# Transformer block with two feed-forwards, recurrent and forgetting branches, memory attention

A Trainium2 kernel in Tile, and a series of changes to it. Each change is traced through the code, then its result is given.

The kernel carries 256 tokens of width 1024 through a gated feed-forward, a mixing stage with a gated recurrence and a forgetting attention, a cross-attention to memory, and a second feed-forward, keeping the residual in `xs`. Weights arrive as `[P, D]` units through `unit`, which loads `raw` by DMA and splits it into `hi` and `lo` float32r parts; TensorE forms each weight product from three float32r matmuls into PSUM. Intermediates are 4 KiB-per-partition tiles of the single tag `m4` in the `data` pool, while short statistics and scratch live in `small` and the constants in `consts`. PSUM has the tags `acc`, `mm` and `tr` with two buffers each, and VectorE and ScalarE evacuate them. Tile derives the waits between conflicting accesses from the recorded reads and writes, and a tile's slot passes on once all accesses to the tile are done.

## The inputs

The reference program's inputs, by name, type and shape:

~~~text
x: float32 [1, 256, 1024]
mem: float32 [1, 256, 1024]
ffn1_pre_g: float32 [1, 1024]
ffn1_w_in: float32 [1, 1024, 5632]
ffn1_w_down: float32 [1, 2816, 1024]
ffn1_post_g: float32 [1, 1024]
mix_pre_g: float32 [1, 1024]
w_in: float32 [1, 1024, 9224]
hg_lb_logits: float32 [2, 8, 128]
hg_norm_g: float32 [1, 1024]
fox_f_bias: float32 [1, 8]
w_branch_a: float32 [1, 1024, 1024]
w_branch_b: float32 [1, 1024, 1024]
b_gate: float32 [1, 2048]
w_out: float32 [1, 1024, 1024]
mix_post_g: float32 [1, 1024]
mem_pre_g: float32 [1, 1024]
mem_kv_g: float32 [1, 1024]
w_mq: float32 [1, 1024, 1024]
w_mkv: float32 [1, 1024, 2048]
w_mo: float32 [1, 1024, 1024]
mem_post_g: float32 [1, 1024]
ffn2_pre_g: float32 [1, 1024]
ffn2_w_in: float32 [1, 1024, 5632]
ffn2_w_down: float32 [1, 2816, 1024]
ffn2_post_g: float32 [1, 1024]
~~~

## The kernel

This version passes the check below.

~~~python
import math
from contextlib import ExitStack
import concourse.bass as bass
import concourse.tile as tile
from concourse import mybir
from concourse.masks import make_identity
from concourse._compat import with_exitstack
F32 = mybir.dt.float32
F32R = mybir.dt.float32r
I32 = mybir.dt.int32
AF = mybir.ActivationFunctionType
ALU = mybir.AluOpType
AX = mybir.AxisListType
P = 128
D = 1024
T = 256
KB = D // P
D_FF = 2816
FC = 256
NFF = D_FF // FC
EPS = 1e-6
BIG = 1e30
LEVELS = (0, 1, 2, 4, 8, 16, 32)
_ORDER = [
    ("f1_in", 4 * NFF), ("f1_dn", 2 * NFF),
    ("q_a", 8), ("f_a", 8), ("i_a", 8), ("g_a", 8), ("q_b", 8), ("k_b", 8), ("v_b", 8),
    ("f_b", 1), ("gates", 16), ("br_a", 8), ("br_b", 8), ("w_out", 8),
    ("mk", 8), ("mv", 8), ("mq", 8), ("mo", 8),
    ("f2_in", 4 * NFF), ("f2_dn", 2 * NFF),
]
_AT = {}
_n = 0
for _name, _cnt in _ORDER:
    _AT[_name] = _n
    _n += _cnt
N_UNITS = _n
@with_exitstack
def block_kernel(ctx: ExitStack, tc: tile.TileContext, wts, x_in, xT_in, mem_in, memT_in, cols, rows, fbias, masks, out):
    nc = tc.nc
    V, S, G, PE = nc.vector, nc.scalar, nc.gpsimd, nc.tensor
    cp = ctx.enter_context(tc.tile_pool(name="consts", bufs=1))
    wp = ctx.enter_context(tc.tile_pool(name="weights", bufs=4))
    mp = ctx.enter_context(tc.tile_pool(name="data", bufs=21))
    sp = ctx.enter_context(tc.tile_pool(name="small", bufs=8))
    dp = ctx.enter_context(tc.tile_pool(name="dram", bufs=1, space=bass.MemoryType.DRAM))
    pp = ctx.enter_context(tc.tile_pool(name="psum", bufs=2, space=bass.MemoryType.PSUM))
    count = [0]
    def nm(s):
        count[0] += 1
        return f"{s}_{count[0]}"
    def m4(shape, dt=F32, n="m"):
        return mp.tile(shape, dt, tag="m4", name=nm(n))
    def s1(n=1, dt=F32, name="s"):
        return sp.tile([P, n], dt, tag=f"s{n}", name=nm(name), bufs=24)
    def acc():
        return pp.tile([P, D], F32, tag="acc", name=nm("acc"), bufs=2)
    def mm():
        return pp.tile([P, 512], F32, tag="mm", name=nm("mm"), bufs=2)
    def trp():
        return pp.tile([P, 512], F32, tag="tr", name=nm("tr"), bufs=2)
    cache = {}
    def unit(name, i):
        u = _AT[name] + i
        if u not in cache:
            raw = wp.tile([P, D], F32, tag="raw", name=nm("raw"), bufs=4)
            nc.sync.dma_start(raw, wts[u])
            hi = wp.tile([P, D], F32R, tag="hi", name=nm("hi"), bufs=8)
            S.copy(hi, raw)
            lo = wp.tile([P, D], F32R, tag="lo", name=nm("lo"), bufs=8)
            V.tensor_tensor(out=lo, in0=raw, in1=hi.bitcast(F32), op=ALU.subtract)
            cache[u] = (hi, lo)
        return cache[u]
    def chunk(name, c):
        return [unit(name, 4 * c + i) for i in range(4)]
    def blk(units, kb):
        hi, lo = units[kb // 2]
        o = (kb % 2) * 512
        return hi[:, o : o + 512], lo[:, o : o + 512]
    def split(hi, lo, src):
        S.copy(hi, src)
        V.tensor_tensor(out=lo, in0=src, in1=hi.bitcast(F32), op=ALU.subtract)
    class Pair:
        def __init__(self):
            self.h = [m4([P, 4, T], F32R, "hT") for _ in range(2)]
            self.l = [m4([P, 4, T], F32R, "lT") for _ in range(2)]
        def hi(self, kb, a=0, b=T):
            return self.h[kb // 4][:, kb % 4, a:b]
        def lo(self, kb, a=0, b=T):
            return self.l[kb // 4][:, kb % 4, a:b]
    def proj_tok(ps, X, units, h):
        a, b = h * P, h * P + P
        for kb in range(KB):
            wh, wl = blk(units, kb)
            PE.matmul(ps, X.hi(kb, a, b), wh, start=(kb == 0), stop=False)
            PE.matmul(ps, X.hi(kb, a, b), wl, start=False, stop=False)
            PE.matmul(ps, X.lo(kb, a, b), wh, start=False, stop=(kb == KB - 1))
    def proj_col(ps, X, units, cb):
        a, b = cb * P, cb * P + P
        for kb in range(KB):
            wh, wl = blk(units, kb)
            PE.matmul(ps, wh[:, a:b], X.hi(kb), start=(kb == 0), stop=False)
            PE.matmul(ps, wh[:, a:b], X.lo(kb), start=False, stop=False)
            PE.matmul(ps, wl[:, a:b], X.hi(kb), start=False, stop=(kb == KB - 1))
    def proj_col2(X, units, cbs):
        ps = mm()
        for j, cb in enumerate(cbs):
            proj_col(ps[:, j * T : (j + 1) * T], X, units, cb)
        return ps.rearrange("p (c t) -> p c t", c=2)
    def bc(a, shape, dim):
        return a.unsqueeze(dim).to_broadcast(shape)
    ident = cp.tile([P, P], F32, name="ident")
    make_identity(nc, ident)
    ones = cp.tile([P, P], F32, name="ones")
    G.memset(ones, 1.0)
    cols_s = cp.tile([P, 80], F32, name="cols_s")
    S.dma_start(cols_s, cols)
    xT_s = [m4([P, 4, T], n="xT") for _ in range(2)]
    for j in range(2):
        S.dma_start(xT_s[j], xT_in[:, 4 * j : 4 * j + 4, :])
    xs = cp.tile([P, 2, D], F32, name="xs")
    for h in range(2):
        S.dma_start(xs[:, h], x_in[:, h])
    fb_s = cp.tile([8, 1], F32, name="fb_s")
    G.dma_start(fb_s, fbias)
    masks_s = cp.tile([P, len(LEVELS), 64], I32, name="masks_s")
    G.dma_start(masks_s, masks)
    junk = cp.tile([P, D], F32, name="junk")
    G_F1, G_MIX, G_MEM, G_KV, G_F2, G_HG, C_LB, C_BG = 0, 8, 16, 24, 32, 40, 48, 64
    def rstd_of(s, n, factor=1.0):
        v = s1(name="v")
        if n == 2:
            V.tensor_scalar(out=v, in0=s[:, 0:1], scalar1=s[:, 1:2], scalar2=D * EPS, op0=ALU.add, op1=ALU.add)
        else:
            V.tensor_scalar(out=v, in0=s, scalar1=D * EPS, scalar2=None, op0=ALU.add)
        y = s1(name="y")
        V.tensor_scalar(out=y.bitcast(I32), in0=v.bitcast(I32), scalar1=-0.5, scalar2=1597463007.0, op0=ALU.mult, op1=ALU.add)
        for c in (3.0, 12.0, 768.0):
            t = s1(name="t")
            V.scalar_tensor_tensor(out=t, in0=v, scalar=y, in1=y, op0=ALU.mult, op1=ALU.mult)
            y2 = s1(name="y")
            V.scalar_tensor_tensor(out=y2, in0=t, scalar=c, in1=y, op0=ALU.subtract, op1=ALU.mult)
            y = y2
        r = s1(name="rstd")
        V.tensor_scalar(out=r, in0=y, scalar1=-factor / 256.0, scalar2=None, op0=ALU.mult)
        return r
    def ssq(dst, src):
        S.activation(junk[:, : src.shape[-1]], src, AF.Square, accum_out=dst)
    def rstd_x(src):
        s = s1(name="ss")
        ssq(s, src)
        return rstd_of(s, 1)
    def row_of(r2):
        ps = trp()
        for h in range(2):
            dg = sp.tile([P, P], F32, tag="diag", name=nm("diag"), bufs=2)
            V.tensor_scalar(out=dg, in0=ident, scalar1=r2[h], scalar2=None, op0=ALU.mult)
            PE.matmul(ps[:, h * P : (h + 1) * P], ones, dg, start=True, stop=True)
        row = sp.tile([P, T], F32, tag="row", name=nm("row"), bufs=2)
        S.copy(row, ps[:, :T])
        return row
    def gain_split(X, kb, src, g, a=0, b=T):
        gs = cols_s[:, g + kb : g + kb + 1]
        S.activation(X.hi(kb, a, b), src, AF.Copy, scale=gs)
        V.scalar_tensor_tensor(out=X.lo(kb, a, b), in0=src, scalar=gs, in1=X.hi(kb, a, b).bitcast(F32), op0=ALU.mult, op1=ALU.subtract)
    def to_T(X, src, h, g):
        for q in range(2):
            ps = trp()
            for j in range(4):
                kb = 4 * q + j
                PE.transpose(ps[:, j * P : (j + 1) * P], src[:, kb * P : (kb + 1) * P], ident)
            for j in range(4):
                gain_split(X, 4 * q + j, ps[:, j * P : (j + 1) * P], g, h * P, h * P + P)
    def load_row(i):
        r = m4([P, D], n="grow")
        nc.sync.dma_start(r, rows[i].partition_broadcast(P))
        return r
    def post(ps, h, grow, factor=1.0):
        s = s1(2, name="ss2")
        for j in range(2):
            ssq(s[:, j : j + 1], ps[:, j * 512 : (j + 1) * 512])
        r = rstd_of(s, 2, factor)
        for j in range(2):
            js = slice(j * 512, (j + 1) * 512)
            t = sp.tile([P, 512], F32, tag="post", name=nm("post"), bufs=2)
            V.scalar_tensor_tensor(out=t, in0=ps[:, js], scalar=r, in1=grow[:, js], op0=ALU.mult, op1=ALU.mult)
            V.tensor_tensor(out=xs[:, h, js], in0=xs[:, h, js], in1=t, op=ALU.add)
    def ffn(w_in, w_dn, X, r2, row, n_tok, grow, finish):
        accs = [acc(), acc()]
        acts = {}
        def act_tok(c, h, act):
            ps = mm()
            proj_tok(ps, X, chunk(w_in, c), h)
            sg = sp.tile([P, FC], F32, tag="sg", name=nm("sg"), bufs=2)
            S.activation(sg, ps[:, :FC], AF.Silu, scale=r2[h])
            a = sp.tile([P, FC], F32, tag="at", name=nm("at"), bufs=2)
            V.scalar_tensor_tensor(out=a, in0=ps[:, FC:], scalar=r2[h], in1=sg, op0=ALU.mult, op1=ALU.mult)
            tr = trp()
            for j in range(2):
                PE.transpose(tr[:, j * P : (j + 1) * P], a[:, j * P : (j + 1) * P], ident)
            split(act[:, 0, :, h * P : (h + 1) * P], act[:, 1, :, h * P : (h + 1) * P], tr[:, :FC].rearrange("p (j t) -> p j t", j=2))
        def act_col(c, act):
            u = chunk(w_in, c)
            pg = proj_col2(X, u, (0, 1))
            z = m4([P, 2, 2, T], n="z")
            rb = bc(row, [P, 2, T], 1)
            V.tensor_tensor(out=z[:, 0], in0=pg, in1=rb, op=ALU.mult)
            S.activation(z[:, 0], z[:, 0], AF.Silu)
            pu = proj_col2(X, u, (2, 3))
            V.tensor_tensor(out=z[:, 1], in0=pu, in1=rb, op=ALU.mult)
            V.tensor_tensor(out=z[:, 0], in0=z[:, 0], in1=z[:, 1], op=ALU.mult)
            split(act[:, 0], act[:, 1], z[:, 0])
        def down(c, hs):
            act = acts[c]
            for h in hs:
                for j in range(2):
                    wh, wl = unit(w_dn, 2 * c + j)
                    ah = act[:, 0, j, h * P : (h + 1) * P]
                    al = act[:, 1, j, h * P : (h + 1) * P]
                    for i, (a, w) in enumerate(((ah, wh), (ah, wl), (al, wh))):
                        for n in range(2):
                            ns = slice(n * 512, (n + 1) * 512)
                            PE.matmul(accs[h][:, ns], a, w[:, ns], start=(c == 0 and j == 0 and i == 0), stop=(c == NFF - 1 and j == 1 and i == 2))
        if n_tok:
            for c in range(n_tok):
                acts[c] = m4([P, 2, 2, T], F32R, "act")
            for h in range(2):
                for c in range(n_tok):
                    act_tok(c, h, acts[c])
        for c in range(n_tok, NFF):
            acts[c] = m4([P, 2, 2, T], F32R, "act")
            act_col(c, acts[c])
            if c <= NFF - 3:
                if c == 2 and n_tok:
                    down(0, (0, 1))
                if c >= 1:
                    down(c - 1, (0, 1))
        for h in range(2):
            for c in range(NFF - 3, NFF):
                down(c, (h,))
            finish(accs[h], h, grow)
    lbv = cp.tile([P, 8], F32, name="lbv")
    olb = cp.tile([P, 8], F32, name="olb")
    l2 = cols_s[:, C_LB : C_LB + 16].rearrange("p (i h) -> p i h", i=2)
    lmx = s1(8, name="lmx")
    V.tensor_tensor(out=lmx, in0=l2[:, 0], in1=l2[:, 1], op=ALU.max)
    le = s1(16, name="le")
    V.tensor_tensor(out=le.rearrange("p (i h) -> p i h", i=2), in0=l2, in1=bc(lmx, [P, 2, 8], 1), op=ALU.subtract)
    S.activation(le, le, AF.Exp)
    lsum = s1(8, name="lsum")
    V.tensor_tensor(out=lsum, in0=le[:, 0:8], in1=le[:, 8:16], op=ALU.add)
    V.reciprocal(lsum, lsum)
    V.tensor_tensor(out=lbv, in0=le[:, 0:8], in1=lsum, op=ALU.mult)
    V.tensor_scalar(out=olb, in0=lbv, scalar1=-1.0, scalar2=1.0, op0=ALU.mult, op1=ALU.add)
    X1 = Pair()
    for kb in range(KB):
        gain_split(X1, kb, xT_s[kb // 4][:, kb % 4, :], G_F1)
    r1 = [rstd_x(xs[:, h]) for h in range(2)]
    row1 = row_of(r1)
    g1 = load_row(0)
    X2 = Pair()
    r2 = [None, None]
    def fin1(ps, h, grow):
        post(ps, h, grow, 0.5)
        to_T(X2, xs[:, h], h, G_MIX)
        r2[h] = rstd_x(xs[:, h])
    ffn("f1_in", "f1_dn", X1, r1, row1, 0, g1, fin1)
    iv = [m4([P, 2, 512], n="iv") for _ in range(2)]
    for h in range(2):
        for c in range(2):
            ps = mm()
            proj_tok(ps, X2, chunk("i_a", c), h)
            S.activation(iv[c][:, h, :], ps, AF.Copy, scale=r2[h])
    row2 = row_of(r2)
    fT, kT_, qT_ = [], [], []
    for c in range(2):
        u = chunk("f_a", c)
        f, k = m4([P, 4, T], n="f"), m4([P, 4, T], n="k")
        for j in range(2):
            js = slice(2 * j, 2 * j + 2)
            ps = proj_col2(X2, u, (2 * j, 2 * j + 1))
            V.tensor_tensor(out=f[:, js], in0=ps, in1=bc(row2, [P, 2, T], 1), op=ALU.mult)
            S.activation(f[:, js], f[:, js], AF.Sigmoid)
            for i in (2 * j, 2 * j + 1):
                hd = 4 * c + i
                V.tensor_scalar(out=f[:, i], in0=f[:, i], scalar1=olb[:, hd : hd + 1], scalar2=lbv[:, hd : hd + 1], op0=ALU.mult, op1=ALU.add)
        V.tensor_scalar(out=k, in0=f, scalar1=-1.0, scalar2=1.0, op0=ALU.mult, op1=ALU.add)
        fT.append(f)
        kT_.append(k)
    for c in range(2):
        u = chunk("q_a", c)
        q = m4([P, 4, T], n="q")
        for j in range(2):
            js = slice(2 * j, 2 * j + 2)
            ps = proj_col2(X2, u, (2 * j, 2 * j + 1))
            z = sp.tile([P, 2, T], F32, tag="z2", name=nm("z2"), bufs=2)
            V.tensor_tensor(out=z, in0=ps, in1=bc(row2, [P, 2, T], 1), op=ALU.mult)
            S.activation(q[:, js], z, AF.Sigmoid)
            V.tensor_tensor(out=q[:, js], in0=q[:, js], in1=z, op=ALU.mult)
        qT_.append(q)
    ATs, A128s = [], []
    def recur(g):
        f, K, Q = fT[g], kT_[g], qT_[g]
        Kf = K.rearrange("p h t -> p (h t)")
        Qf = Q.rearrange("p h t -> p (h t)")
        AT = m4([P, 4, 2, P], n="AT")
        aux = m4([P, D], n="aux")
        ATd = aux[:, :512].rearrange("p (a t) -> p a t", t=64)
        A128 = aux[:, 512:].rearrange("p (h t) -> p h t", h=4)
        G.memset(aux[:, :512], 0.0)
        G.memset(AT[64:128, :, :, 0:64], 0.0)
        ff = f.rearrange("p h t -> p (h t)")
        Tn = m4([P, D], n="T2")
        cur, nxt = ff, Tn
        for li, m in enumerate(LEVELS):
            ps = mm()
            for i in range(4):
                for b in range(2):
                    for c in range(2):
                        t0 = 128 * b + 64 * c
                        o = (i * 2 + b) * 64
                        PE.matmul(ps[64 * c : 64 * c + 64, o : o + 64], K[:, i, t0 : t0 + 64], Q[:, i, t0 : t0 + 64], start=True, stop=True)
            V.copy_predicated(ATd, bc(masks_s[:, li], [P, 8, 64], 1), ps.rearrange("p (a t) -> p a t", t=64))
            if m == 0:
                V.tensor_tensor(out=Q, in0=Q, in1=f, op=ALU.mult)
                continue
            n = D // (2 * m)
            Tv = cur[:, : 2 * n].rearrange("p (a i) -> p a i", i=2)
            Qv = Qf.rearrange("p (a i m) -> p a i m", i=2, m=m)[:, :, 1]
            Kv = Kf.rearrange("p (a i m) -> p a i m", i=2, m=m)[:, :, 0]
            V.tensor_tensor(out=Qv, in0=Qv, in1=bc(Tv[:, :, 0], [P, n, m], 2), op=ALU.mult)
            V.tensor_tensor(out=Kv, in0=Kv, in1=bc(Tv[:, :, 1], [P, n, m], 2), op=ALU.mult)
            V.tensor_tensor(out=nxt[:, :n], in0=Tv[:, :, 0], in1=Tv[:, :, 1], op=ALU.mult)
            cur, nxt = nxt, cur
        ATd4 = aux[:, :512].rearrange("p (h b t) -> p h b t", h=4, b=2)
        S.copy(AT[0:64, :, :, 0:64], ATd4[0:64])
        S.copy(AT[64:128, :, :, 64:128], ATd4[64:128])
        ps = mm()
        for i in range(4):
            for b in range(2):
                o = (i * 2 + b) * 64
                PE.matmul(ps[0:64, o : o + 64], K[:, i, 128 * b : 128 * b + 64], Q[:, i, 128 * b + 64 : 128 * b + 128], start=True, stop=True)
        S.copy(AT[0:64, :, :, 64:128], ps[0:64].rearrange("p (h b t) -> p h b t", h=4, b=2))
        n = D // 128
        Tv = cur[:, : 2 * n].rearrange("p (a i) -> p a i", i=2)
        Qv = Qf.rearrange("p (a i m) -> p a i m", i=2, m=64)[:, :, 1]
        Kv = Kf.rearrange("p (a i m) -> p a i m", i=2, m=64)[:, :, 0]
        V.tensor_tensor(out=Qv, in0=Qv, in1=bc(Tv[:, :, 0], [P, n, 64], 2), op=ALU.mult)
        V.tensor_tensor(out=Kv, in0=Kv, in1=bc(Tv[:, :, 1], [P, n, 64], 2), op=ALU.mult)
        ps = mm()
        for i in range(4):
            PE.matmul(ps[:, i * P : (i + 1) * P], K[:, i, 0:128], Q[:, i, 128:256], start=True, stop=True)
        S.copy(A128, ps.rearrange("p (h t) -> p h t", h=4))
        ATs.append(AT)
        A128s.append(A128)
    recur(0)
    recur(1)
    Gt = [m4([P, 2, 512], n="G") for _ in range(2)]
    for c in range(2):
        u = chunk("g_a", c)
        for h in range(2):
            ps = mm()
            proj_tok(ps, X2, u, h)
            sg = sp.tile([P, 512], F32, tag="z2", name=nm("z2"), bufs=2)
            S.activation(sg, ps, AF.Sigmoid, scale=r2[h])
            V.scalar_tensor_tensor(out=Gt[c][:, h, :], in0=ps, scalar=r2[h], in1=sg, op0=ALU.mult, op1=ALU.mult)
    kb_, qb_, vb_ = [], [], []
    for c in range(2):
        for name, lst, sc in (("k_b", kb_, 1.0), ("q_b", qb_, 1.0 / math.sqrt(128.0))):
            u = chunk(name, c)
            t = m4([P, 4, T], n=name)
            for j in range(2):
                ps = proj_col2(X2, u, (2 * j, 2 * j + 1))
                for i in range(2):
                    V.scalar_tensor_tensor(out=t[:, 2 * j + i], in0=ps[:, i], scalar=sc, in1=row2, op0=ALU.mult, op1=ALU.mult)
            lst.append(t)
        if c == 0:
            wh, wl = unit("f_b", 0)
            pf = mm()
            for kb in range(KB):
                ks = slice(kb * P, (kb + 1) * P)
                PE.matmul(pf[:, :T], wh[:, ks], X2.hi(kb), start=(kb == 0), stop=False)
                PE.matmul(pf[:, :T], wh[:, ks], X2.lo(kb), start=False, stop=False)
                PE.matmul(pf[:, :T], wl[:, ks], X2.hi(kb), start=False, stop=(kb == KB - 1))
            fz = sp.tile([8, T], F32, tag="fz", name="fz", bufs=1)
            fa = sp.tile([8, T], F32, tag="fa", name="fa", bufs=1)
            V.tensor_tensor(out=fz, in0=pf[0:8, :T], in1=row2[0:8], op=ALU.mult)
            V.tensor_scalar(out=fz, in0=fz, scalar1=fb_s, scalar2=None, op0=ALU.add)
            V.scalar_tensor_tensor(out=fa, in0=fz, scalar=-1.0, in1=fz, op0=ALU.mult, op1=ALU.max)
            S.activation(fa, fa, AF.Exp, scale=-1.0)
            S.activation(fa, fa, AF.Ln, bias=1.0)
            V.scalar_tensor_tensor(out=fa, in0=fz, scalar=0.0, in1=fa, op0=ALU.min, op1=ALU.subtract)
            cc = sp.tile([8, T], F32, tag="cc", name="cc", bufs=1)
            V.tensor_tensor_scan(out=cc, data0=ones[0:8, 0:1].to_broadcast([8, T]), data1=fa, initial=0.0, op0=ALU.mult, op1=ALU.add)
            cd = dp.tile([8, T], F32, name="cd")
            G.dma_start(cd, cc)
            cbc, cbm = [], []
            for g in range(2):
                t = m4([P, 4, T], n="cbc")
                G.dma_start(t, cd[4 * g : 4 * g + 4, :].partition_broadcast(P))
                t2 = m4([P, 4, T], n="cbm")
                G.affine_select(out=t2.rearrange("p h (b s) -> p (h b) s", b=2), in_=t.rearrange("p h (b s) -> p (h b) s", b=2), pattern=[[0, 8], [-1, P]], compare_op=ALU.is_ge, fill=BIG, base=0, channel_multiplier=1)
                cbc.append(t)
                cbm.append(t2)
            ct = s1(16, name="ct")
            pc = trp()
            for h in range(2):
                PE.transpose(pc[:, h * 8 : h * 8 + 8], cc[:, h * P : (h + 1) * P], ident[0:8, 0:8])
            V.tensor_copy(ct, pc[:, :16])
    for c in range(2):
        u = chunk("v_b", c)
        t = m4([P, 2, 512], n="v_b")
        for h in range(2):
            ps = mm()
            proj_tok(ps, X2, u, h)
            S.activation(t[:, h, :], ps, AF.Copy, scale=r2[h])
        vb_.append(t)
    OA = Pair()
    oas = []
    for h in range(2):
        ps = acc()
        for hd in range(8):
            g, i = hd // 4, hd % 4
            o = ps[:, hd * P : (hd + 1) * P]
            isl = slice(i * P, (i + 1) * P)
            PE.matmul(o, ATs[g][:, i, h, :], iv[g][:, h, isl], start=True, stop=(h == 0))
            if h == 1:
                PE.matmul(o, A128s[g][:, i, :], iv[g][:, 0, isl], start=False, stop=True)
        s = s1(2, name="ss2")
        for j in range(2):
            ssq(s[:, j : j + 1], ps[:, j * 512 : (j + 1) * 512])
        r = rstd_of(s, 2)
        oa = m4([P, D], n="oa")
        for j in range(2):
            js = slice(j * 512, (j + 1) * 512)
            V.scalar_tensor_tensor(out=oa[:, js], in0=ps[:, js], scalar=r, in1=Gt[j][:, h, :], op0=ALU.mult, op1=ALU.mult)
        oas.append(oa)
        to_T(OA, oa, h, G_HG)
    OB = Pair()
    def fox(g):
        k, q, v = kb_[g], qb_[g], vb_[g]
        cb, cm = cbc[g], cbm[g]
        pT0 = m4([P, 4, T], n="pT0")
        pT1 = sp.tile([P, 4, P], F32, tag="pT1", name=nm("pT1"), bufs=1)
        for h in range(2):
            ns = P * (h + 1)
            if h == 0:
                ps = mm()
                p = sp.tile([P, 4, P], F32, tag="p0", name=nm("p0"), bufs=1)
            else:
                ps = acc()
                p = m4([P, 4, T], n="p1")
            pv = ps.rearrange("p (i s) -> p i s", i=4)
            mx, sm = s1(4, name="mx"), s1(4, name="sm")
            for i in range(4):
                PE.matmul(pv[:, i], q[:, i, h * P : (h + 1) * P], k[:, i, :ns], start=True, stop=True)
            for i in range(4):
                c1 = ct[:, h * 8 + 4 * g + i : h * 8 + 4 * g + i + 1]
                if h == 1:
                    V.scalar_tensor_tensor(out=p[:, i, 0:P], in0=pv[:, i, 0:P], scalar=c1, in1=cb[:, i, 0:P], op0=ALU.add, op1=ALU.subtract)
                ds_ = slice(h * P, (h + 1) * P)
                V.scalar_tensor_tensor(out=p[:, i, ds_], in0=pv[:, i, ds_], scalar=c1, in1=cm[:, i, ds_], op0=ALU.add, op1=ALU.subtract)
            V.tensor_reduce(out=mx, in_=p, axis=AX.X, op=ALU.max, negate=True)
            for i in range(4):
                S.activation(p[:, i], p[:, i], AF.Exp, bias=mx[:, i : i + 1], accum_out=sm[:, i : i + 1])
            V.reciprocal(sm, sm)
            V.tensor_tensor(out=p, in0=p, in1=bc(sm, [P, 4, ns], 2), op=ALU.mult)
            for b in range(h + 1):
                tr = trp()
                for i in range(4):
                    PE.transpose(tr[:, i * P : (i + 1) * P], p[:, i, b * P : (b + 1) * P], ident)
                trv = tr.rearrange("p (i s) -> p i s", i=4)
                if b == 0:
                    S.copy(pT0[:, :, h * P : (h + 1) * P], trv)
                else:
                    V.tensor_copy(pT1, trv)
        po = acc()
        for i in range(4):
            isl = slice(i * P, (i + 1) * P)
            PE.matmul(po[:, i * T : (i + 1) * T], v[:, 0, isl], pT0[:, i], start=True, stop=False)
            PE.matmul(po[:, i * T + P : (i + 1) * T], v[:, 1, isl], pT1[:, i], start=False, stop=True)
            if i % 2 == 1:
                i2 = slice(i - 1, i + 1)
                split(OB.h[g][:, i2], OB.l[g][:, i2], po[:, (i - 1) * T : (i + 1) * T].rearrange("p (a t) -> p a t", a=2))
    fox(0)
    fox(1)
    zs = []
    for c in range(4):
        u = chunk("gates", c)
        z = m4([P, 4, T], n="zg")
        for j in range(2):
            ps = proj_col2(X2, u, (2 * j, 2 * j + 1))
            V.tensor_tensor(out=z[:, 2 * j : 2 * j + 2], in0=ps, in1=bc(row2, [P, 2, T], 1), op=ALU.mult)
        zs.append(z)
    for c in (0, 2, 1, 3):
        for i in range(4):
            bcol = C_BG + 4 * c + i
            S.activation(zs[c][:, i], zs[c][:, i], AF.Sigmoid, bias=cols_s[:, bcol : bcol + 1])
    g2 = load_row(1)
    Y = Pair()
    for c in range(2):
        ua, ub = chunk("br_a", c), chunk("br_b", c)
        for j in range(2):
            js = slice(2 * j, 2 * j + 2)
            za, zb = zs[c][:, js], zs[2 + c][:, js]
            pa = proj_col2(OA, ua, (2 * j, 2 * j + 1))
            V.tensor_tensor(out=za, in0=pa, in1=za, op=ALU.mult)
            pb = proj_col2(OB, ub, (2 * j, 2 * j + 1))
            V.tensor_tensor(out=zb, in0=pb, in1=zb, op=ALU.mult)
            V.tensor_tensor(out=za, in0=za, in1=zb, op=ALU.add)
            split(Y.h[c][:, js], Y.l[c][:, js], za)
    def rows_proj(ps, X, name, h, kbs, first, last):
        a, b = h * P, h * P + P
        for kb in kbs:
            wh, wl = unit(name, kb)
            for i, (xx, w) in enumerate(((X.hi(kb, a, b), wh), (X.hi(kb, a, b), wl), (X.lo(kb, a, b), wh))):
                for n in range(2):
                    ns = slice(n * 512, (n + 1) * 512)
                    PE.matmul(ps[:, ns], xx, w[:, ns], start=(kb == first and i == 0), stop=(kb == last and i == 2))
    memT_s = [m4([P, 4, T], n="memT") for _ in range(2)]
    for j in range(2):
        nc.sync.dma_start(memT_s[j], memT_in[:, 4 * j : 4 * j + 4, :])
    M = Pair()
    for kb in range(KB):
        gain_split(M, kb, memT_s[kb // 4][:, kb % 4, :], G_KV)
    rm = []
    for h in range(2):
        ms = m4([P, D], n="ms")
        nc.sync.dma_start(ms, mem_in[:, h])
        rm.append(rstd_x(ms))
    rowm = row_of(rm)
    X3 = Pair()
    r3 = [None, None]
    po = [acc(), acc()]
    for h in range(2):
        rows_proj(po[h], Y, "w_out", h, range(0, 4), 0, 7)
    for h in range(2):
        rows_proj(po[h], Y, "w_out", h, range(4, 8), 0, 7)
        post(po[h], h, g2)
        to_T(X3, xs[:, h], h, G_MEM)
        r3[h] = rstd_x(xs[:, h])
    kM, qM, vM = [], [], []
    for c in range(2):
        u = chunk("mk", c)
        t = m4([P, 4, T], n="kM")
        for j in range(2):
            ps = proj_col2(M, u, (2 * j, 2 * j + 1))
            V.tensor_tensor(out=t[:, 2 * j : 2 * j + 2], in0=ps, in1=bc(rowm, [P, 2, T], 1), op=ALU.mult)
        kM.append(t)
    row3 = row_of(r3)
    for c in range(2):
        u = chunk("mq", c)
        t = m4([P, 4, T], n="qM")
        for j in range(2):
            ps = proj_col2(X3, u, (2 * j, 2 * j + 1))
            for i in range(2):
                V.scalar_tensor_tensor(out=t[:, 2 * j + i], in0=ps[:, i], scalar=1.0 / 16.0, in1=row3, op0=ALU.mult, op1=ALU.mult)
        qM.append(t)
    pTs = [m4([P, 4, T], n="pT") for _ in range(2)]
    for h in range(2):
        ps = acc()
        pv = ps.rearrange("p (i s) -> p i s", i=4)
        for i in range(4):
            for j in range(2):
                b = 2 * (i % 2) + j
                PE.matmul(pv[:, i], qM[i // 2][:, b, h * P : (h + 1) * P], kM[i // 2][:, b, :], start=(j == 0), stop=(j == 1))
        mx, sm = s1(4, name="mx"), s1(4, name="sm")
        V.tensor_reduce(out=mx, in_=pv, axis=AX.X, op=ALU.max, negate=True)
        p = m4([P, 4, T], n="pm")
        for i in range(4):
            S.activation(p[:, i], pv[:, i], AF.Exp, bias=mx[:, i : i + 1], accum_out=sm[:, i : i + 1])
        V.reciprocal(sm, sm)
        V.tensor_tensor(out=p, in0=p, in1=bc(sm, [P, 4, T], 2), op=ALU.mult)
        for b in range(2):
            tr = trp()
            for i in range(4):
                PE.transpose(tr[:, i * P : (i + 1) * P], p[:, i, b * P : (b + 1) * P], ident)
            trv = tr.rearrange("p (i s) -> p i s", i=4)
            if b == 0:
                S.copy(pTs[b][:, :, h * P : (h + 1) * P], trv)
            else:
                V.tensor_copy(pTs[b][:, :, h * P : (h + 1) * P], trv)
    for c in range(2):
        u = chunk("mv", c)
        t = m4([P, 2, 512], n="vM")
        for h in range(2):
            ps = mm()
            proj_tok(ps, M, u, h)
            S.activation(t[:, h, :], ps, AF.Copy, scale=rm[h])
        vM.append(t)
    g3 = load_row(2)
    AO = Pair()
    for i in range(4):
        ps = mm()
        for j in range(2):
            b = 2 * (i % 2) + j
            for sb in range(2):
                PE.matmul(ps[:, j * T : (j + 1) * T], vM[i // 2][:, sb, b * P : (b + 1) * P], pTs[sb][:, i], start=(sb == 0), stop=(sb == 1))
        i2 = slice(2 * (i % 2), 2 * (i % 2) + 2)
        split(AO.h[i // 2][:, i2], AO.l[i // 2][:, i2], ps.rearrange("p (a t) -> p a t", a=2))
    X4 = Pair()
    r4 = [None, None]
    po = [acc(), acc()]
    for h in range(2):
        rows_proj(po[h], AO, "mo", h, range(0, 8), 0, 7)
        post(po[h], h, g3)
        to_T(X4, xs[:, h], h, G_F2)
        r4[h] = rstd_x(xs[:, h])
    row4 = row_of(r4)
    g4 = load_row(3)
    def fin2(ps, h, grow):
        post(ps, h, grow, 0.5)
        nc.sync.dma_start(out[h * P : (h + 1) * P, :], xs[:, h])
    ffn("f2_in", "f2_dn", X4, r4, row4, 2, g4, fin2)
def _layout(inputs):
    import numpy as np
    a = {k: np.asarray(v) for k, v in inputs.items()}
    f32 = np.float32
    def by_cols(w):
        n = w.shape[1] // 512
        return w.reshape(4, 2, P, n, 512).transpose(3, 0, 2, 1, 4).reshape(n * 4, P, D)
    def ff_cols(w):
        w = w.reshape(4, 2, P, 2, NFF, FC).transpose(4, 0, 2, 1, 3, 5)
        return w.reshape(NFF * 4, P, D)
    def by_rows(w):
        return w.reshape(-1, P, D)
    wi = a["w_in"][0]
    names = ("q_a", "f_a", "i_a", "g_a", "q_b", "k_b", "v_b")
    parts = {n: by_cols(wi[:, i * D : (i + 1) * D]) for i, n in enumerate(names)}
    fb = np.zeros((KB, P, P), f32)
    fb[:, :, :8] = wi[:, 7 * D : 7 * D + 8].reshape(KB, P, 8)
    parts["f_b"] = fb.transpose(1, 0, 2).reshape(1, P, D)
    parts["gates"] = by_cols(wi[:, 7 * D + 8 :])
    parts["br_a"] = by_cols(a["w_branch_a"][0])
    parts["br_b"] = by_cols(a["w_branch_b"][0])
    parts["w_out"] = by_rows(a["w_out"][0])
    parts["mk"] = by_cols(a["w_mkv"][0][:, :D])
    parts["mv"] = by_cols(a["w_mkv"][0][:, D:])
    parts["mq"] = by_cols(a["w_mq"][0])
    parts["mo"] = by_rows(a["w_mo"][0])
    for f in ("1", "2"):
        parts[f"f{f}_in"] = ff_cols(a[f"ffn{f}_w_in"][0])
        parts[f"f{f}_dn"] = by_rows(a[f"ffn{f}_w_down"][0])
    wts = np.concatenate([parts[n] for n, _ in _ORDER], axis=0)
    def nat(x):
        return x[0].reshape(2, P, D).transpose(1, 0, 2)
    def tra(x):
        return x[0].T.reshape(KB, P, T).transpose(1, 0, 2)
    def col(v):
        return v.reshape(-1, P).T
    cols = np.concatenate(
        [col(a[n][0]) for n in ("ffn1_pre_g", "mix_pre_g", "mem_pre_g", "mem_kv_g", "ffn2_pre_g", "hg_norm_g")]
        + [a["hg_lb_logits"].reshape(16, P).T, col(a["b_gate"][0])],
        axis=1,
    )
    rows = np.stack([a[n][0] for n in ("ffn1_post_g", "mix_post_g", "mem_post_g", "ffn2_post_g")])
    s = np.arange(P)[:, None] % 64
    t = np.arange(64)[None, :]
    masks = np.stack(
        [((s == t) if m == 0 else ((s // m) % 2 == 0) & (t // m == s // m + 1)).astype(np.int32) for m in LEVELS], axis=1
    )
    r = {
        "wts": wts, "x": nat(a["x"]), "xT": tra(a["x"]), "mem": nat(a["mem"]), "memT": tra(a["mem"]),
        "cols": cols, "rows": rows, "fbias": a["fox_f_bias"][0].reshape(8, 1), "masks": masks,
    }
    return {k: np.ascontiguousarray(v) for k, v in r.items()}
def kernel(**inputs):
    import concourse.bacc as _bacc
    from concourse.bass_utils import run_bass_kernel_spmd as _run
    nc = _bacc.Bacc("TRN2", target_bir_lowering=False, num_devices=1)
    arrays, args = {}, []
    for name, a in _layout(inputs).items():
        arrays[f"in_{name}_dram"] = a
        args.append(nc.dram_tensor(f"in_{name}_dram", a.shape, mybir.dt.from_np(a.dtype), kind="ExternalInput").ap())
    args.append(nc.dram_tensor("out_0_dram", (T, D), F32, kind="ExternalOutput").ap())
    with tile.TileContext(nc) as tc:
        block_kernel(tc, *args)
    r = _run(nc, [arrays], core_ids=[0])
    return r.results[0]["out_0_dram"].reshape(1, T, D)
~~~

## The check

Each version is built for the chip and then run in the instruction-level simulator with its race detector on. The run must end, and the outputs must be finite and agree with the reference within bounds. A version can fail by a data race (a PSUM bank conflict among them), a semaphore race, a deadlock, NaN or inf, wrong values, a read of memory that it has not written, or a refusal by the build. The simulator fills memory that was never written with NaN and refuses most reads of bytes that still belong to an earlier tile. Tile gives a tile its slot at its first write; tiles of one tag take their slots in the order in which the code first writes them, while other ready work may be reordered; a deadlock over slots is found when the kernel is built.

## Change 1, to the kernel above

~~~diff
--- before.py
+++ after.py
@@ -64,9 +64,9 @@
         if u not in cache:
             raw = wp.tile([P, D], F32, tag="raw", name=nm("raw"), bufs=4)
             nc.sync.dma_start(raw, wts[u])
-            hi = wp.tile([P, D], F32R, tag="hi", name=nm("hi"), bufs=8)
+            hi = wp.tile([P, D], F32R, tag="hi", name=nm("hi"), bufs=9)
             S.copy(hi, raw)
-            lo = wp.tile([P, D], F32R, tag="lo", name=nm("lo"), bufs=8)
+            lo = wp.tile([P, D], F32R, tag="lo", name=nm("lo"), bufs=9)
             V.tensor_tensor(out=lo, in0=raw, in1=hi.bitcast(F32), op=ALU.subtract)
             cache[u] = (hi, lo)
         return cache[u]
~~~

The change raises `bufs` from 8 to 9 for the `hi` and `lo` weight tiles in `unit`. Two things are to be checked: whether the pools `weights`, `data`, `small` and `consts` together still fit the SBUF bytes available per partition, and whether every `hi` and `lo` pair kept in `cache` holds its slot until its last matmul has read it.

A `raw`, `hi` or `lo` tile is `[P, D]` at four bytes, 4 KiB a partition, so four `raw`, nine `hi` and nine `lo` slots make `weights` 88 KiB. An `m4` tile is 4 KiB, and 21 slots make `data` 84 KiB. `consts` holds `xs` (8 KiB), `junk` (4), `masks_s` (1.75), `ident` and `ones` (0.5 each) and smaller tiles, 15.2 KiB in all. `small` needs 4.5 KiB for the 24-slot tags `s1` to `s16`, padded to 32 bytes, and 22 KiB for the rest.

All four pools stay open together. The Trainium skill's page "SBUF — State Buffer" puts the usable part of a partition at 208 KiB. The first three pools take 187.2 KiB, and the 20.8 KiB left do not hold the 26.5 KiB of `small`.

At most eight `cache` pairs are in use at once, as with `br_a` and `br_b`, and a slot frees only after its last access, so they hold. The build stops at `small`.

Verdict: the build refuses it.

Result: the version was refused by the build.

~~~text
ValueError: Not enough space for pool "small" with 26.5 kb per partition, max_allocated=0 in MemoryType.SB. There was 20.6875 kb per partition left
  Pool allocated at kernel.py:44
  line 676, in kernel: block_kernel(tc, *args)
~~~

## Change 2, to the kernel above

~~~diff
--- before.py
+++ after.py
@@ -35,12 +35,12 @@
     _n += _cnt
 N_UNITS = _n
 @with_exitstack
-def block_kernel(ctx: ExitStack, tc: tile.TileContext, wts, x_in, xT_in, mem_in, memT_in, cols, rows, fbias, masks, out):
+def block_kernel(ctx: ExitStack, tc: tile.TileContext, wts, x_in, xT_in, mem_in, memT_in, cols, rows, fbias, masks, out, dbg=None):
     nc = tc.nc
     V, S, G, PE = nc.vector, nc.scalar, nc.gpsimd, nc.tensor
     cp = ctx.enter_context(tc.tile_pool(name="consts", bufs=1))
     wp = ctx.enter_context(tc.tile_pool(name="weights", bufs=4))
-    mp = ctx.enter_context(tc.tile_pool(name="data", bufs=21))
+    mp = ctx.enter_context(tc.tile_pool(name="data", bufs=20))
     sp = ctx.enter_context(tc.tile_pool(name="small", bufs=8))
     dp = ctx.enter_context(tc.tile_pool(name="dram", bufs=1, space=bass.MemoryType.DRAM))
     pp = ctx.enter_context(tc.tile_pool(name="psum", bufs=2, space=bass.MemoryType.PSUM))
@@ -64,9 +64,9 @@
         if u not in cache:
             raw = wp.tile([P, D], F32, tag="raw", name=nm("raw"), bufs=4)
             nc.sync.dma_start(raw, wts[u])
-            hi = wp.tile([P, D], F32R, tag="hi", name=nm("hi"), bufs=8)
+            hi = wp.tile([P, D], F32R, tag="hi", name=nm("hi"), bufs=9)
             S.copy(hi, raw)
-            lo = wp.tile([P, D], F32R, tag="lo", name=nm("lo"), bufs=8)
+            lo = wp.tile([P, D], F32R, tag="lo", name=nm("lo"), bufs=9)
             V.tensor_tensor(out=lo, in0=raw, in1=hi.bitcast(F32), op=ALU.subtract)
             cache[u] = (hi, lo)
         return cache[u]
@@ -172,7 +172,7 @@
                 gain_split(X, 4 * q + j, ps[:, j * P : (j + 1) * P], g, h * P, h * P + P)
     def load_row(i):
         r = m4([P, D], n="grow")
-        nc.sync.dma_start(r, rows[i].partition_broadcast(P))
+        nc.sync.dma_start(r, rows[i : i + 1, :].partition_broadcast(P) if False else rows[i].partition_broadcast(P))
         return r
     def post(ps, h, grow, factor=1.0):
         s = s1(2, name="ss2")
@@ -264,6 +264,7 @@
         to_T(X2, xs[:, h], h, G_MIX)
         r2[h] = rstd_x(xs[:, h])
     ffn("f1_in", "f1_dn", X1, r1, row1, 0, g1, fin1)
+    if dbg: nc.sync.dma_start(dbg["x1"], xs)
     iv = [m4([P, 2, 512], n="iv") for _ in range(2)]
     for h in range(2):
         for c in range(2):
@@ -385,7 +386,7 @@
             fa = sp.tile([8, T], F32, tag="fa", name="fa", bufs=1)
             V.tensor_tensor(out=fz, in0=pf[0:8, :T], in1=row2[0:8], op=ALU.mult)
             V.tensor_scalar(out=fz, in0=fz, scalar1=fb_s, scalar2=None, op0=ALU.add)
-            V.scalar_tensor_tensor(out=fa, in0=fz, scalar=-1.0, in1=fz, op0=ALU.mult, op1=ALU.max)
+            V.tensor_scalar(out=fa, in0=fz, scalar1=0.0, scalar2=None, op0=ALU.abs_max)
             S.activation(fa, fa, AF.Exp, scale=-1.0)
             S.activation(fa, fa, AF.Ln, bias=1.0)
             V.scalar_tensor_tensor(out=fa, in0=fz, scalar=0.0, in1=fa, op0=ALU.min, op1=ALU.subtract)
@@ -483,6 +484,11 @@
                 split(OB.h[g][:, i2], OB.l[g][:, i2], po[:, (i - 1) * T : (i + 1) * T].rearrange("p (a t) -> p a t", a=2))
     fox(0)
     fox(1)
+    if dbg:
+        for j in range(2):
+            nc.sync.dma_start(dbg["oa"][:, j], oas[j])
+            nc.sync.dma_start(dbg["ob"][:, 0, 4*j:4*j+4], OB.h[j].bitcast(F32))
+            nc.sync.dma_start(dbg["ob"][:, 1, 4*j:4*j+4], OB.l[j].bitcast(F32))
     zs = []
     for c in range(4):
         u = chunk("gates", c)
@@ -538,6 +544,7 @@
         post(po[h], h, g2)
         to_T(X3, xs[:, h], h, G_MEM)
         r3[h] = rstd_x(xs[:, h])
+    if dbg: nc.sync.dma_start(dbg["x2"], xs)
     kM, qM, vM = [], [], []
     for c in range(2):
         u = chunk("mk", c)
@@ -605,6 +612,7 @@
         post(po[h], h, g3)
         to_T(X4, xs[:, h], h, G_F2)
         r4[h] = rstd_x(xs[:, h])
+    if dbg: nc.sync.dma_start(dbg["x3"], xs)
     row4 = row_of(r4)
     g4 = load_row(3)
     def fin2(ps, h, grow):
~~~

The change lowers `data` from 21 to 20 buffers, raises `hi` and `lo` from 8 to 9, uses `ALU.abs_max` for `fa`, and adds optional `dbg` stores. Two things are to be checked: whether 20 slots of `m4` cover the tiles live at once in code order, and whether the pools with nine `hi` and nine `lo` slots fit in an SBUF partition.

Before the first `v_b` tile, code order keeps four tiles of `X2` and two each of `iv`, `AT`, `aux`, `Gt`, `kb_`, `qb_`, `cbc` and `cbm`: 20. The matmuls on `ATs` and `A128s` need only these and two free `acc` tiles, so they can run ahead and free six. With two `v_b` tiles there are 16. `oa` frees its slot after its transposes, so `OA` brings 20, and the score matmuls of `fox(0)` free a `kb_` and a `qb_` tile for the second `oa`. Twenty slots can suffice.

In KiB a partition, `consts` takes 15.2 (`xs` 8, `junk` 4), `weights` 4 × 4 + 9 × 4 + 9 × 4 = 88, `data` 20 × 4 = 80 and `small` 26.5, which is 209.7 together. The Trainium skill's page "SBUF — State Buffer" leaves 208 usable. After the first three pools 24.8 remain, and `small` does not fit.

As arithmetic, `ALU.abs_max` with 0.0 gives the |`fz`| of the line it replaces, and the `dbg` stores are not issued while `dbg` is `None`; neither takes SBUF bytes.

Verdict: the build refuses it.

Result: the version was refused by the build.

~~~text
ValueError: Not enough space for pool "small" with 26.5 kb per partition, max_allocated=0 in MemoryType.SB. There was 24.6875 kb per partition left
  Pool allocated at kernel.py:44
  line 684, in kernel: block_kernel(tc, *args)
~~~

## Change 3, to the kernel above

~~~diff
--- before.py
+++ after.py
@@ -35,12 +35,12 @@
     _n += _cnt
 N_UNITS = _n
 @with_exitstack
-def block_kernel(ctx: ExitStack, tc: tile.TileContext, wts, x_in, xT_in, mem_in, memT_in, cols, rows, fbias, masks, out):
+def block_kernel(ctx: ExitStack, tc: tile.TileContext, wts, x_in, xT_in, mem_in, memT_in, cols, rows, fbias, masks, out, dbg=None):
     nc = tc.nc
     V, S, G, PE = nc.vector, nc.scalar, nc.gpsimd, nc.tensor
     cp = ctx.enter_context(tc.tile_pool(name="consts", bufs=1))
     wp = ctx.enter_context(tc.tile_pool(name="weights", bufs=4))
-    mp = ctx.enter_context(tc.tile_pool(name="data", bufs=21))
+    mp = ctx.enter_context(tc.tile_pool(name="data", bufs=27))
     sp = ctx.enter_context(tc.tile_pool(name="small", bufs=8))
     dp = ctx.enter_context(tc.tile_pool(name="dram", bufs=1, space=bass.MemoryType.DRAM))
     pp = ctx.enter_context(tc.tile_pool(name="psum", bufs=2, space=bass.MemoryType.PSUM))
@@ -64,9 +64,9 @@
         if u not in cache:
             raw = wp.tile([P, D], F32, tag="raw", name=nm("raw"), bufs=4)
             nc.sync.dma_start(raw, wts[u])
-            hi = wp.tile([P, D], F32R, tag="hi", name=nm("hi"), bufs=8)
+            hi = wp.tile([P, D], F32R, tag="hi", name=nm("hi"), bufs=9)
             S.copy(hi, raw)
-            lo = wp.tile([P, D], F32R, tag="lo", name=nm("lo"), bufs=8)
+            lo = wp.tile([P, D], F32R, tag="lo", name=nm("lo"), bufs=9)
             V.tensor_tensor(out=lo, in0=raw, in1=hi.bitcast(F32), op=ALU.subtract)
             cache[u] = (hi, lo)
         return cache[u]
@@ -172,7 +172,7 @@
                 gain_split(X, 4 * q + j, ps[:, j * P : (j + 1) * P], g, h * P, h * P + P)
     def load_row(i):
         r = m4([P, D], n="grow")
-        nc.sync.dma_start(r, rows[i].partition_broadcast(P))
+        nc.sync.dma_start(r, rows[i : i + 1, :].partition_broadcast(P) if False else rows[i].partition_broadcast(P))
         return r
     def post(ps, h, grow, factor=1.0):
         s = s1(2, name="ss2")
@@ -264,6 +264,7 @@
         to_T(X2, xs[:, h], h, G_MIX)
         r2[h] = rstd_x(xs[:, h])
     ffn("f1_in", "f1_dn", X1, r1, row1, 0, g1, fin1)
+    if dbg: nc.sync.dma_start(dbg["x1"], xs)
     iv = [m4([P, 2, 512], n="iv") for _ in range(2)]
     for h in range(2):
         for c in range(2):
@@ -385,7 +386,7 @@
             fa = sp.tile([8, T], F32, tag="fa", name="fa", bufs=1)
             V.tensor_tensor(out=fz, in0=pf[0:8, :T], in1=row2[0:8], op=ALU.mult)
             V.tensor_scalar(out=fz, in0=fz, scalar1=fb_s, scalar2=None, op0=ALU.add)
-            V.scalar_tensor_tensor(out=fa, in0=fz, scalar=-1.0, in1=fz, op0=ALU.mult, op1=ALU.max)
+            V.tensor_scalar(out=fa, in0=fz, scalar1=0.0, scalar2=None, op0=ALU.abs_max)
             S.activation(fa, fa, AF.Exp, scale=-1.0)
             S.activation(fa, fa, AF.Ln, bias=1.0)
             V.scalar_tensor_tensor(out=fa, in0=fz, scalar=0.0, in1=fa, op0=ALU.min, op1=ALU.subtract)
@@ -483,6 +484,11 @@
                 split(OB.h[g][:, i2], OB.l[g][:, i2], po[:, (i - 1) * T : (i + 1) * T].rearrange("p (a t) -> p a t", a=2))
     fox(0)
     fox(1)
+    if dbg:
+        for j in range(2):
+            nc.sync.dma_start(dbg["oa"][:, j], oas[j])
+            nc.sync.dma_start(dbg["ob"][:, 0, 4*j:4*j+4], OB.h[j].bitcast(F32))
+            nc.sync.dma_start(dbg["ob"][:, 1, 4*j:4*j+4], OB.l[j].bitcast(F32))
     zs = []
     for c in range(4):
         u = chunk("gates", c)
@@ -538,6 +544,7 @@
         post(po[h], h, g2)
         to_T(X3, xs[:, h], h, G_MEM)
         r3[h] = rstd_x(xs[:, h])
+    if dbg: nc.sync.dma_start(dbg["x2"], xs)
     kM, qM, vM = [], [], []
     for c in range(2):
         u = chunk("mk", c)
@@ -605,6 +612,7 @@
         post(po[h], h, g3)
         to_T(X4, xs[:, h], h, G_F2)
         r4[h] = rstd_x(xs[:, h])
+    if dbg: nc.sync.dma_start(dbg["x3"], xs)
     row4 = row_of(r4)
     g4 = load_row(3)
     def fin2(ps, h, grow):
~~~

The change raises `data` from 21 to 27 buffers and `hi` and `lo` from 8 to 9, uses `ALU.abs_max` for `fa`, and adds optional `dbg` stores. Two things are to be checked: whether all SBUF pools at these sizes fit in the bytes available per partition, and whether `ALU.abs_max` with 0.0 leaves the absolute value of `fz` in `fa`.

The pools are entered as `consts`, `weights`, `data`, `small` and all stay open to the end. `consts` holds `xs` (8 KiB a partition), `junk` (4 KiB), `masks_s` (1.75 KiB), `ident` and `ones` (0.5 KiB each), `cols_s` and three tiles of a few bytes, 15.2 KiB. Each `raw`, `hi` and `lo` slot is 4 KiB, so 4 + 9 + 9 slots make `weights` 88 KiB. Each `m4` slot is 4 KiB, so 27 make `data` 108 KiB. A trn2 partition has 224 KiB, of which 16 KiB is DMA-descriptor scratch. Of the other 208 KiB, `consts` and `weights` take 103.2, and the 104.8 that remain are too few for `data`, before `small` asks for anything.

As arithmetic, the larger of |`fz`| and 0 is the absolute value. The line it replaces takes the larger of -`fz` and `fz`, which is the same value. The missing bytes are what stops the build.

Verdict: the build refuses it.

Result: the version was refused by the build.

~~~text
ValueError: Not enough space for pool "data" with 108 kb per partition, max_allocated=0 in MemoryType.SB. There was 104.6875 kb per partition left
  Pool allocated at kernel.py:43
  line 684, in kernel: block_kernel(tc, *args)
~~~

## Change 4, to the kernel above

This one passes the check and is taken as given; later changes start from it.

~~~diff
--- before.py
+++ after.py
@@ -35,7 +35,7 @@
     _n += _cnt
 N_UNITS = _n
 @with_exitstack
-def block_kernel(ctx: ExitStack, tc: tile.TileContext, wts, x_in, xT_in, mem_in, memT_in, cols, rows, fbias, masks, out):
+def block_kernel(ctx: ExitStack, tc: tile.TileContext, wts, x_in, xT_in, mem_in, memT_in, cols, rows, fbias, masks, out, dbg=None):
     nc = tc.nc
     V, S, G, PE = nc.vector, nc.scalar, nc.gpsimd, nc.tensor
     cp = ctx.enter_context(tc.tile_pool(name="consts", bufs=1))
@@ -172,7 +172,7 @@
                 gain_split(X, 4 * q + j, ps[:, j * P : (j + 1) * P], g, h * P, h * P + P)
     def load_row(i):
         r = m4([P, D], n="grow")
-        nc.sync.dma_start(r, rows[i].partition_broadcast(P))
+        nc.sync.dma_start(r, rows[i : i + 1, :].partition_broadcast(P) if False else rows[i].partition_broadcast(P))
         return r
     def post(ps, h, grow, factor=1.0):
         s = s1(2, name="ss2")
@@ -264,6 +264,7 @@
         to_T(X2, xs[:, h], h, G_MIX)
         r2[h] = rstd_x(xs[:, h])
     ffn("f1_in", "f1_dn", X1, r1, row1, 0, g1, fin1)
+    if dbg: nc.sync.dma_start(dbg["x1"], xs)
     iv = [m4([P, 2, 512], n="iv") for _ in range(2)]
     for h in range(2):
         for c in range(2):
@@ -483,6 +484,11 @@
                 split(OB.h[g][:, i2], OB.l[g][:, i2], po[:, (i - 1) * T : (i + 1) * T].rearrange("p (a t) -> p a t", a=2))
     fox(0)
     fox(1)
+    if dbg:
+        for j in range(2):
+            nc.sync.dma_start(dbg["oa"][:, j], oas[j])
+            nc.sync.dma_start(dbg["ob"][:, 0, 4*j:4*j+4], OB.h[j].bitcast(F32))
+            nc.sync.dma_start(dbg["ob"][:, 1, 4*j:4*j+4], OB.l[j].bitcast(F32))
     zs = []
     for c in range(4):
         u = chunk("gates", c)
@@ -538,6 +544,7 @@
         post(po[h], h, g2)
         to_T(X3, xs[:, h], h, G_MEM)
         r3[h] = rstd_x(xs[:, h])
+    if dbg: nc.sync.dma_start(dbg["x2"], xs)
     kM, qM, vM = [], [], []
     for c in range(2):
         u = chunk("mk", c)
@@ -605,6 +612,7 @@
         post(po[h], h, g3)
         to_T(X4, xs[:, h], h, G_F2)
         r4[h] = rstd_x(xs[:, h])
+    if dbg: nc.sync.dma_start(dbg["x3"], xs)
     row4 = row_of(r4)
     g4 = load_row(3)
     def fin2(ps, h, grow):
~~~

## Change 5, on top of change 4

~~~diff
--- before.py
+++ after.py
@@ -40,7 +40,7 @@
     V, S, G, PE = nc.vector, nc.scalar, nc.gpsimd, nc.tensor
     cp = ctx.enter_context(tc.tile_pool(name="consts", bufs=1))
     wp = ctx.enter_context(tc.tile_pool(name="weights", bufs=4))
-    mp = ctx.enter_context(tc.tile_pool(name="data", bufs=21))
+    mp = ctx.enter_context(tc.tile_pool(name="data", bufs=27))
     sp = ctx.enter_context(tc.tile_pool(name="small", bufs=8))
     dp = ctx.enter_context(tc.tile_pool(name="dram", bufs=1, space=bass.MemoryType.DRAM))
     pp = ctx.enter_context(tc.tile_pool(name="psum", bufs=2, space=bass.MemoryType.PSUM))
@@ -64,9 +64,9 @@
         if u not in cache:
             raw = wp.tile([P, D], F32, tag="raw", name=nm("raw"), bufs=4)
             nc.sync.dma_start(raw, wts[u])
-            hi = wp.tile([P, D], F32R, tag="hi", name=nm("hi"), bufs=8)
+            hi = wp.tile([P, D], F32R, tag="hi", name=nm("hi"), bufs=9)
             S.copy(hi, raw)
-            lo = wp.tile([P, D], F32R, tag="lo", name=nm("lo"), bufs=8)
+            lo = wp.tile([P, D], F32R, tag="lo", name=nm("lo"), bufs=9)
             V.tensor_tensor(out=lo, in0=raw, in1=hi.bitcast(F32), op=ALU.subtract)
             cache[u] = (hi, lo)
         return cache[u]
@@ -172,7 +172,7 @@
                 gain_split(X, 4 * q + j, ps[:, j * P : (j + 1) * P], g, h * P, h * P + P)
     def load_row(i):
         r = m4([P, D], n="grow")
-        nc.sync.dma_start(r, rows[i : i + 1, :].partition_broadcast(P) if False else rows[i].partition_broadcast(P))
+        nc.sync.dma_start(r, rows[i].partition_broadcast(P))
         return r
     def post(ps, h, grow, factor=1.0):
         s = s1(2, name="ss2")
@@ -386,7 +386,7 @@
             fa = sp.tile([8, T], F32, tag="fa", name="fa", bufs=1)
             V.tensor_tensor(out=fz, in0=pf[0:8, :T], in1=row2[0:8], op=ALU.mult)
             V.tensor_scalar(out=fz, in0=fz, scalar1=fb_s, scalar2=None, op0=ALU.add)
-            V.scalar_tensor_tensor(out=fa, in0=fz, scalar=-1.0, in1=fz, op0=ALU.mult, op1=ALU.max)
+            V.tensor_scalar(out=fa, in0=fz, scalar1=0.0, scalar2=None, op0=ALU.abs_max)
             S.activation(fa, fa, AF.Exp, scale=-1.0)
             S.activation(fa, fa, AF.Ln, bias=1.0)
             V.scalar_tensor_tensor(out=fa, in0=fz, scalar=0.0, in1=fa, op0=ALU.min, op1=ALU.subtract)
@@ -544,7 +544,6 @@
         post(po[h], h, g2)
         to_T(X3, xs[:, h], h, G_MEM)
         r3[h] = rstd_x(xs[:, h])
-    if dbg: nc.sync.dma_start(dbg["x2"], xs)
     kM, qM, vM = [], [], []
     for c in range(2):
         u = chunk("mk", c)
@@ -612,7 +611,6 @@
         post(po[h], h, g3)
         to_T(X4, xs[:, h], h, G_F2)
         r4[h] = rstd_x(xs[:, h])
-    if dbg: nc.sync.dma_start(dbg["x3"], xs)
     row4 = row_of(r4)
     g4 = load_row(3)
     def fin2(ps, h, grow):
~~~

The change raises `data` from 21 to 27 buffers and `hi` and `lo` from 8 to 9, computes `fa` with `ALU.abs_max`, restores the plain source in `load_row`, and drops two `dbg` stores. Two things are to be checked: whether `ALU.abs_max` with 0.0 gives the absolute value of `fz`, and whether the enlarged pools fit together in an SBUF partition.

The new line reads `fz` and writes `fa` with `scalar1=0.0` and `op0=ALU.abs_max`. As arithmetic, the larger of |`fz`| and 0 is |`fz`|, the value that `Exp` with `scale=-1.0` expects. The line it replaces takes the larger of -`fz` and `fz`, which is the same value.

In the pools, each `m4` slot is 4 KiB a partition, and 27 make `data` 108 KiB. Four `raw`, nine `hi` and nine `lo` slots of 4 KiB make `weights` 88 KiB. `consts`, with `xs` at 8 KiB, `junk` at 4 KiB, `masks_s` at 1.75 KiB, `ident` and `ones` at 0.5 KiB each and `cols_s`, comes to 15.2 KiB. All stay open together. A trn2 partition offers 208 KiB, which is 224 less 16 of DMA-descriptor scratch. `consts` and `weights` leave 104.8 KiB, 3.2 KiB short of `data`, and `small` would still need 26.5 KiB. The build ends at `data`.

Verdict: the build refuses it.

Result: the version was refused by the build.

~~~text
ValueError: Not enough space for pool "data" with 108 kb per partition, max_allocated=0 in MemoryType.SB. There was 104.6875 kb per partition left
  Pool allocated at kernel.py:43
  line 682, in kernel: block_kernel(tc, *args)
~~~
